# A change to a kernel

A Trainium2 kernel in Tile for eight cores. Each change is traced through the code before it is run; then its result is given, and at the end why.

## The inputs

From the reference program:

~~~python
D_MODEL = 2048
BATCH = 1
SEQ = 256
DEPTH = 1
RET_HEADS = 8
RET_DK = 128
RET_DV = 256
RET_CHUNK = 128
ROPE_BASE = 10000.0
SWA_Q_HEADS = 16
SWA_KV_HEADS = 4
SWA_HEAD_DIM = 64
SWA_WINDOW = 128
SWA_BLOCK = 128
D_FF = 5632
CONV_WIDTH = 3
RMS_EPS = 1e-6
RET_QK_W = RET_HEADS * RET_DK
RET_V_W = RET_HEADS * RET_DV
SWA_Q_W = SWA_Q_HEADS * SWA_HEAD_DIM
SWA_KV_W = SWA_KV_HEADS * SWA_HEAD_DIM
IN_WIDTHS = (RET_QK_W, RET_QK_W, RET_V_W, RET_V_W, SWA_Q_W, SWA_KV_W, SWA_KV_W, D_MODEL, D_MODEL)
IN_WIDTH = sum(IN_WIDTHS)
IN_SPLITS = tuple(int(s) for s in np.cumsum(IN_WIDTHS)[:-1])
kernel_name = "hybrid_retention_swa_sink_convffn"
_drawn_inputs = setup_float32
def setup_float32(seed: int = 0) -> dict:
    key = jax.random.key(0)
    ks = jax.random.split(key, 16)
    f = jnp.float32
    L = DEPTH
    def nrm(k, shape, scale):
        return jax.random.normal(k, shape, f) * scale
    return {
        "x": jax.random.normal(ks[0], (BATCH, SEQ, D_MODEL), f),
        "g_pre_mix": 1.0 + nrm(ks[1], (L, D_MODEL), 0.02),
        "w_in": nrm(ks[2], (L, D_MODEL, IN_WIDTH), D_MODEL ** -0.5),
        "w_ret_o": nrm(ks[3], (L, RET_V_W, D_MODEL), RET_V_W ** -0.5),
        "w_swa_o": nrm(ks[4], (L, SWA_Q_W, D_MODEL), SWA_Q_W ** -0.5),
        "w_out": nrm(ks[5], (L, D_MODEL, D_MODEL), D_MODEL ** -0.5),
        "swa_sinks": nrm(ks[6], (L, SWA_Q_HEADS), 0.5),
        "g_post_mix": 1.0 + nrm(ks[7], (L, D_MODEL), 0.02),
        "g_pre_ffn": 1.0 + nrm(ks[8], (L, D_MODEL), 0.02),
        "w_up": nrm(ks[9], (L, D_MODEL, 2 * D_FF), D_MODEL ** -0.5),
        "conv_w": nrm(ks[10], (L, CONV_WIDTH, 2 * D_FF), CONV_WIDTH ** -0.5),
        "conv_b": nrm(ks[11], (L, 2 * D_FF), 0.01),
        "w_down": nrm(ks[12], (L, D_FF, D_MODEL), D_FF ** -0.5),
        "g_post_ffn": 1.0 + nrm(ks[13], (L, D_MODEL), 0.02),
    }
def setup_float32(seed=0):
    import zlib
    import numpy as np
    out = dict(_drawn_inputs(seed))
    spreads = {}
    factors = {'swa_sinks': 5.094,
     'g_post_mix': 3.433,
     'g_pre_ffn': 3.452,
     'conv_b': 6.883,
     'g_post_ffn': 4.806}
    for name, (base, spread) in spreads.items():
        noise = np.random.default_rng([zlib.crc32(name.encode()), seed]).standard_normal(out[name].shape)
        drawn = base * np.exp(spread * noise) if base else spread * noise
        out[name] = __import__('jax').numpy.asarray(drawn.astype(out[name].dtype))
    for name, factor in factors.items():
        out[name] = (out[name] * factor).astype(out[name].dtype)
    return out
def setup_inputs():
    return {k: jnp.asarray(v).astype(jnp.bfloat16) for k, v in setup_float32(0).items()}
~~~

## The kernel

This version passes the check below.

~~~python
import ml_dtypes
import numpy as np
import concourse.bass as bass
from concourse import mybir
from concourse.replica_groups import get_hbm_peer
BF = mybir.dt.bfloat16
F32 = mybir.dt.float32
ACT = mybir.ActivationFunctionType
OP = mybir.AluOpType
AX = mybir.AxisListType
RG = [list(range(8))]
EPS = 1e-6
KT = 16
WAXES = ("core_a", "core_b", "hbm")
def input_shard_spec():
    return {
        "w_ret_o": (None, None, WAXES),
        "w_swa_o": (None, None, WAXES),
        "w_out": (None, WAXES, None),
        "w_down": (None, WAXES, None),
    }
def _tables():
    d = 128
    inv = 1.0 / (10000.0 ** (np.arange(0, d, 2, dtype=np.float64) / d))
    n = np.arange(16, dtype=np.float64)[None, :]
    a, b = 16 * inv[:, None] * n, inv[:, None] * n
    trig = np.concatenate(
        [np.concatenate([np.cos(a), f * np.sin(a), np.cos(b), f * np.sin(b)], axis=1) for f in (1.0, -1.0)], axis=0)
    lg = np.log(1.0 - 2.0 ** (-5.0 - np.arange(8, dtype=np.float64)))[None, :]
    return trig.astype(np.float32), lg.astype(np.float32)
def kernel(tc, ins, outs):
    with (
        tc.sbuf_pool(name="wp", bufs=1) as wp,
        tc.sbuf_pool(name="sb", bufs=1) as sb,
        tc.sbuf_pool(name="tp", bufs=3) as tp,
        tc.psum_pool(name="ps", bufs=4) as pm,
        tc.psum_pool(name="pb", bufs=4) as pb,
    ):
        with tc.manual_schedule():
            _body(tc, ins, outs, wp, sb, tp, pm, pb)
def _body(tc, ins, outs, wp, sb, tp, pm, pb):
    nc = tc.nc
    x = ins["x"][0]
    w_in, w_up = ins["w_in"][0], ins["w_up"][0]
    w_ret_o, w_swa_o, w_out, w_down = (ins[n][0] for n in ("w_ret_o", "w_swa_o", "w_out", "w_down"))
    out = outs[0][0]
    V, S, T, G = nc.vector, nc.scalar, nc.tensor, nc.gpsimd
    trig_n, lg_n = _tables()
    d_trig = nc.inline_tensor(trig_n, name="c_trig")
    d_lg = nc.inline_tensor(lg_n, name="c_lg")
    def mm_ps(shape, dtype=F32):
        return pm.tile(shape, dtype, name="mm", tag="mm")
    def sbt(name, shape, dtype=BF, tag=None):
        return sb.tile(shape, dtype, name=name, tag=tag or name)
    def f256(name, shape=(128, 256)):
        return tp.tile(list(shape), F32, name=name, tag="f256", bufs=9)
    def b256(name):
        return tp.tile([128, 256], BF, name=name, tag="b256", bufs=5)
    xs = [sbt(f"x{h}", [128, 2048], tag=f"row{h}") for h in range(2)]
    grow = sbt("grow", [16, 128])
    msk = sbt("msk", [128, 2, 128])
    trig = sbt("trig", [128, 2, 256], F32)
    trt = sbt("trt", [128, 4, 16], F32)
    g3 = sbt("g3", [8, 3, 256])
    idb = sbt("idb", [128, 128])
    sel = sbt("sel", [8, 16, 8])
    blk = sbt("blk", [128, 16, 8], F32)
    idf = sbt("idf", [128, 128], F32)
    ones = sbt("ones", [128, 128], F32)
    nhalf = sbt("nhalf", [128, 1], F32)
    lnb = sbt("lnb", [128, 1], F32)
    sqT, skT = sbt("sqT", [128, 256]), sbt("skT", [128, 2, 256])
    nc.sync.dma_start(out=xs[0][:], in_=x[0:128, :])
    nc.scalar.dma_start(out=grow[:], in_=ins["g_pre_mix"][0].rearrange("(k p) -> k p", p=128))
    nc.scalar.dma_start(out=trt[:], in_=d_trig[:, :].rearrange("p (t n) -> p t n", t=4))
    def keep(t, pattern, base, cm, op, fill=0.0):
        G.affine_select(out=t, in_=t, pattern=pattern, compare_op=op, fill=fill, base=base, channel_multiplier=cm)
    V.memset(idb[:], 1.0)
    keep(idb[:], [[-1, 128]], 0, 1, OP.is_equal)
    V.memset(nhalf[:], -0.5)
    V.memset(msk[:], 0.0)
    V.memset(sel[:], 1.0)
    V.memset(blk[:], 1.0 / 2048)
    V.memset(lnb[:], float(np.log(128.0 ** -0.5)))
    V.memset(skT[:], 0.0)
    V.memset(ones[:], 1.0)
    e1 = [sbt(f"e1_{h}", [128, 8, 384]) for h in range(2)]
    r1 = [sbt(f"r1_{h}", [128, 8, 256]) for h in range(2)]
    h2 = [sbt(f"h2_{h}", [128, 8, 256]) for h in range(2)]
    r2 = [t[:, :, 0:256] for t in e1]
    yo = r1
    pidg = nc.gpsimd.partition_id()
    dec = sbt("dec", [128, 256], F32)
    snk = sbt("snk", [128, 2])
    lg = sbt("lg", [128, 1], F32)
    pid = nc.sync.partition_id()
    odd, odd_v, odd_s = pid % 2, nc.vector.partition_id() % 2, nc.scalar.partition_id() % 2
    odd_t = nc.tensor.partition_id() % 2
    chain = []
    def sync_after(d, a):
        tc.add_manual_dep(d.ins, a.ins.name,
                          mybir.DependencyInfo(mybir.DependencyClass.Sync, mybir.DependencyReason.DATA),
                          reason="transfer order")
    def ld(out, in_, depth=2, after=()):
        d = nc.sync.dma_start(out=out, in_=in_)
        deps = [chain[-depth]] if depth and len(chain) >= depth else []
        for a in (*deps, *after):
            sync_after(d, a)
        chain.append(d)
        return d
    def half_off(s, odd, unit):
        return odd * unit if s == 0 else unit - odd * unit
    def cols(base, width, idx, s):
        return w_in[bass.ds(half_off(s, odd, 1024), 1024), bass.ds(idx * width + base, width)].rearrange(
            "(k p) c -> p k c", p=128)
    wx = wp.tile([128, 12288], BF, name="wx", tag="wx")
    wy = wp.tile([128, 12288], BF, name="wy", tag="wy")
    wa0 = wx[:, 0:8192].rearrange("p (k c) -> p k c", k=8)
    w_ro = wp.tile([128, 16, 256], BF, name="w_ro")
    w_so = wp.tile([128, 8, 256], BF, name="w_so")
    w_o = wp.tile([128, 2, 2048], BF, name="w_o")
    kvh = pid // 2
    w_sq, w_kv, w_k, w_q = wa0[:, :, 0:256], wa0[:, :, 256:384], wa0[:, :, 384:640], wa0[:, :, 640:896]
    w_vs, w_g, w_gr, w_gs = (t.rearrange("p (k c) -> p k c", k=16) for t in (
        wx[:, 8192:12288], wy[:, 0:4096], wy[:, 4096:8192], wy[:, 8192:12288]))
    for s in range(2):
        nc.sync.dma_start(out=xs[1][:, s * 1024:(s + 1) * 1024], in_=x[128:256, bass.ds(half_off(s, odd, 1024), 1024)])
        if s == 0:
            ld(w_sq, cols(6144, 256, kvh, 0), 0)
            ld(wa0[:, :, 256:320], cols(7168, 64, kvh, 0), 0)
            ld(wa0[:, :, 320:384], cols(7424, 64, kvh, 0), 0)
    ld(w_k, cols(1024, 256, kvh, 0), 0)
    ld(w_q, cols(0, 256, kvh, 0), 4)
    for base, w in ((2048, w_vs), (4096, w_g), (7680, w_gr), (9728, w_gs)):
        for s in range(2):
            ld(w[:, s * 8:s * 8 + 8, :], cols(base, 256, pid, s), 2 if base < 6144 else 3)
    sd = nc.sync.dma_start
    crow = sbt("crow", [44, 128])
    consts, crows = [], []
    gb = sbt("gb", [128, 3, 256])
    gpost, gpre, gpost2 = (gb[:, i, :] for i in range(3))
    for i, n in enumerate(("g_post_mix", "g_pre_ffn", "g_post_ffn")):
        sd(out=g3[:, i, :], in_=ins[n][0].rearrange("(g c) -> g c", c=256))
    xr = [sbt(f"xr{h}", [128, 256]) for h in range(2)]
    for h in range(2):
        consts.append(lambda h=h: sd(out=xr[h][:], in_=x[bass.ds(pid * 16 + h * 128, 16), :].rearrange(
            "a (g c) -> a g c", g=8)))
    for src, nj, o in ((ins["conv_w"][0], 3, 0), (ins["conv_b"], 1, 33)):
        for s in range(2):
            r0 = o + s * 5 * nj
            crows.append(lambda src=src, nj=nj, s=s, r0=r0: nc.gpsimd.dma_start(
                out=crow[r0:r0 + 5 * nj, :],
                in_=src[:, bass.ds(pidg * 704 + 5632 * s, 640)].rearrange("j (b p) -> j b p", p=128)))
            r1_ = o + 10 * nj
            crows.append(lambda src=src, nj=nj, s=s, r0=r1_: nc.gpsimd.dma_start(
                out=crow[r0:r0 + nj, s * 64:s * 64 + 64], in_=src[:, bass.ds(pidg * 704 + 5632 * s + 640, 64)]))
    def some_consts(n):
        for _ in range(min(n, len(consts))):
            consts.pop(0)()
    for k0 in (0, 8):
        ld(w_ro[:, k0:k0 + 8, :], w_ret_o[k0 * 128:(k0 + 8) * 128, :].rearrange("(k p) c -> p k c", p=128), 3)
    def out_loads(after):
        ld(w_so[:], w_swa_o.rearrange("(k p) c -> p k c", p=128), 3, after)
        for kb in range(2):
            ld(w_o[:, kb, :], w_out[kb * 128:(kb + 1) * 128, :], 3)
    w_u, w_d = [None] * 2, [None] * 3
    def ffn_loads():
        for i in range(2):
            c0, n = (0, 384)[i], (384, 320)[i]
            t = wp.tile([128, 12288], BF, name=f"w_u{i}", tag=("wx", "wy")[i])
            w_u[i] = t = t[:].rearrange("p (k s c) -> p k s c", k=KT, s=2)
            for s in (1, 0):
                for k0 in range(0, KT, 4):
                    yield lambda **kw: ld(
                        t[:, k0:k0 + 4, s, 0:n],
                        w_up[k0 * 128:(k0 + 4) * 128, bass.ds(pid * 704 + (5632 * s + c0), n)].rearrange(
                            "(k p) c -> p k c", p=128), **{"depth": 3, **kw})
        for i in range(3):
            t = w_d[i] = wp.tile([128, 2, 2048], BF, name=f"w_d{i}", tag=f"w_d{i}")
            for j in range(2):
                r0 = (2 * i + j) * 128
                if (i, j) != (2, 1):
                    yield lambda **kw: ld(t[:, j, :], w_down[r0:r0 + 128, :], **kw)
                else:
                    for q in range(2):
                        yield lambda **kw: ld(t[q * 64:q * 64 + 64, 1, 0:1024],
                                              w_down[r0:r0 + 64, q * 1024:(q + 1) * 1024], **kw)
    ffn_ld = ffn_loads()
    def load_more(n, after=(), **kw):
        for i in range(n):
            f = next(ffn_ld, None)
            if f is not None:
                f(after=after if i == 0 else (), **kw)
    hT = [sbt(f"hT{h}", [128, KT, 128]) for h in range(2)]
    rbc = sbt("rbc", [128, 256], F32)
    trg = sbt("trg", [128, 2, 256], F32)
    gcol = sbt("gcol", [128, 16], F32)
    rstd, rstdh, rstd8, ssx = (sbt(n, [128, 2], F32) for n in ("rstd", "rstdh", "rstd8", "ss_"))
    ssx = sbt("ssx", [128, 3], F32)
    snkf = sbt("snkf", [128, 2], F32)
    snd = [sbt(f"snd{h}", [128, 384]) for h in range(2)]
    s0, s1 = sbt("s0", [128, 256]), sbt("s1", [128, 128])
    vv = [sbt(f"vv{h}", [128, 256]) for h in range(2)]
    sv = [sbt(f"sv{h}", [128, 2, 64]) for h in range(2)]
    thg = [sbt(f"thg{n}", [128, 2, 2, 128], F32) for n in range(2)]
    def exch(cc, i, dst, src, **kw):
        inc = cc.remote_dma_broadcast_einops(dst, src, remote_sem=cc.sems[i], **kw)
        cc.wait_inc(cc.sems[i], inc, acquire=[dst])
    def allgather(cc, i, dst, src):
        exch(cc, i, dst[:], src[:], repeat="R p f -> S p R f")
    def scatter(cc, sems, dst, src, h):
        exch(cc, sems[h], dst[:, :, h * 128:(h + 1) * 128],
             src[:, h * 1024:(h + 1) * 1024].rearrange("p (g c) -> p g c", g=8), rearrange="R (S a) g c -> S (a g) R c")
    def half_cols(w, nb):
        h, q = nb // 2, nb % 2
        return w.rearrange("p (g h c) -> p h g c", h=2, c=128)[:, h, 4 * q:4 * q + 4, :]
    fillers = []
    def fill(n):
        while n > 0 and fillers:
            try:
                n -= next(fillers[0])
            except StopIteration:
                fillers.pop(0)
    def drain(g):
        for _ in g:
            pass
        if g in fillers:
            fillers.remove(g)
    prcv = sbt("prcv", [128, 4, 256])
    def half_proj(p, w, h):
        for b in range(w.shape[2] // 128):
            for k in range(8):
                T.matmul(p[:, b, h * 128:(h + 1) * 128], w[:, k, b * 128:(b + 1) * 128], hT[h][:, k, :],
                         start=(k == 0), stop=(k == 7))
    def pair_ps():
        return pb.tile([128, 2, 256], F32, name="hp", tag="big")
    def to_peer(psnd, p, i):
        S.copy(psnd[:, i:i + 1, :], p[:, bass.ds(1 - odd_s, 1), :])
    def own_sum(p, i, t=None):
        t = f256("ps") if t is None else t
        V.tensor_tensor(t[:].unsqueeze(1), p[:, bass.ds(odd_v, 1), :], prcv[:, i:i + 1, :], OP.add)
        return t
    def pair_send(cc, psnd, i, lo, hi):
        for arm in tc.SwitchCoreId([mybir.EngineType.Pool], n=128):
            peer = get_hbm_peer(arm.pa)
            cc.remote_dma(prcv[:, lo:hi, :], psnd[:, lo:hi, :], remote_sem=cc.sems[i], pid=peer.peer_pid,
                          routing_id=peer.peer_routing_id, dma_engine_mask=peer.peer_dma_mask)
        cc.wait_inc(cc.sems[i], 16, acquire=[prcv[:, lo:hi, :]])
    def gates(n, s):
        w = (w_gr, w_gs)[s]
        p = pb.tile([128, 2, 128], F32, name="gp", tag="big")
        for b in range(2):
            for k in range(KT):
                T.matmul(p[:, b, :], w[:, k, b * 128:(b + 1) * 128], hT[n][:, k, :],
                         start=(k == 0), stop=(k == KT - 1))
                if (b, k) != (1, KT - 1):
                    yield 1
        gt = f256("gt", (128, 2, 128))
        V.tensor_tensor(gt[:], p[:], rbc[:, n * 128:(n + 1) * 128].unsqueeze(1).to_broadcast([128, 2, 128]), OP.mult)
        S.activation(thg[n][:, s], gt[:], ACT.Tanh, scale=0.5)
        yield 1
    def rope(p, name):
        a, b = f256("rope_a"), f256("rope_b")
        G.tensor_tensor(a[:], p[:], trg[:, 0, :], OP.mult)
        V.tensor_tensor(b[0:64, :], p[64:128, :], trg[64:128, 1, :], OP.mult)
        V.tensor_tensor(b[64:128, :], p[0:64, :], trg[0:64, 1, :], OP.mult)
        q = sbt(name, [128, 256])
        V.tensor_tensor(q[:], a[:], b[:], OP.add)
        return q
    sw = {}
    def swa_scores(n):
        nk = 128 * (n + 1)
        p = mm_ps([128, 2, 256])
        for j in range(2):
            T.matmul(p[:, j, 0:nk], sqT[:, n * 128:(n + 1) * 128], skT[:, j, 0:nk], start=True, stop=True)
        mk = msk[:].rearrange("p a n -> p (a n)")[:, 256 - nk:256].unsqueeze(1).to_broadcast([128, 2, nk])
        sc = tp.tile([128, 2, 256], F32, name="sc", tag="sm", bufs=4)
        V.scalar_tensor_tensor(sc[:, :, 0:nk], p[:, :, 0:nk], rstd8[:, n:n + 1], mk, OP.mult, OP.add)
        sw[n] = dict(nk=nk, sc=sc)
    def swa_max(n):
        s = sw[n]
        nk, sc = s["nk"], s["sc"]
        m, d, nm = (tp.tile([128, 2], F32, name=i) for i in ("m", "d", "nm"))
        V.tensor_reduce(m[:], sc[:, :, 0:nk], AX.X, OP.max)
        V.tensor_tensor(m[:], m[:], snkf[:], OP.max)
        V.tensor_scalar(nm[:], m[:], -1.0, None, OP.mult)
        V.tensor_tensor(d[:], snkf[:], m[:], OP.subtract)
        e = tp.tile([128, 2, 256], F32, name="e", tag="sm", bufs=4)
        sm, es = (tp.tile([128, 2], F32, name=i) for i in ("smx", "es"))
        for j in range(2):
            S.activation(e[:, j, 0:nk], sc[:, j, 0:nk], ACT.Exp, bias=nm[:, j:j + 1], accum_out=sm[:, j:j + 1])
        S.activation(es[:], d[:], ACT.Exp)
        s.update(e=e, sm=sm, es=es)
    def swa_norm(n):
        s = sw[n]
        nk, e, sm, es = s["nk"], s["e"], s["sm"], s["es"]
        V.tensor_tensor(sm[:], sm[:], es[:], OP.add)
        V.reciprocal(sm[:], sm[:])
        pp = tp.tile([128, 2, 256], BF, name="pp", tag="smb", bufs=4)
        for j in range(2):
            V.tensor_scalar(pp[:, j, 0:nk], e[:, j, 0:nk], sm[:, j:j + 1], None, OP.mult)
        s["pp"] = pp
    def swa_trans(n):
        pp = sw[n]["pp"]
        pt = mm_ps([128, 2, 2, 128], BF)
        for j in range(2):
            for c in range(n + 1):
                T.transpose(pt[:, j, c, :], pp[:, j, c * 128:(c + 1) * 128], idb[:])
        pT = tp.tile([128, 2, 2, 128], BF, name="pT", tag="smb", bufs=4)
        S.copy(pT[:, :, 0:n + 1, :], pt[:, :, 0:n + 1, :])
        sw[n]["pT"] = pT
    def swa_out(n):
        pT = sw[n]["pT"]
        po = mm_ps([128, 2, 128])
        for j in range(2):
            for c in range(n + 1):
                T.matmul(po[:, j, :], sv[c][:].rearrange("p a c -> p (a c)"), pT[:, j, c, :],
                         start=(c == 0), stop=(c == n))
        S.copy(snd[n][0:64, 256:384], po[0:64, 0, :])
        S.copy(snd[n][64:128, 256:384], po[64:128, 1, :])
    rt_ = {}
    def ret_gate(n):
        p = mm_ps([128, 256])
        for k in range(KT):
            T.matmul(p[:], hT[n][:, k, :], w_g[:, k, :], start=(k == 0), stop=(k == KT - 1))
        th, g2 = f256("th"), f256("g2")
        S.activation(th[:], p[:], ACT.Tanh, scale=rstdh[:, n:n + 1])
        V.scalar_tensor_tensor(g2[:], th[:], 1.0, p[:], OP.add, OP.mult)
        rt_.setdefault(n, {}).update(g2=g2)
    def ret_out(n):
        po = mm_ps([128, 256])
        if n == 0:
            T.matmul(po[:], s0[:, 0:128], vv[0][:], start=True, stop=True)
        else:
            T.matmul(po[:], s0[:, 128:256], vv[0][:], start=True, stop=False)
            T.matmul(po[:], s1[:], vv[1][:], start=False, stop=True)
        ss = tp.tile([128, 1], F32, name="ss")
        jk = b256("jk")
        S.activation(jk[:], po[:], ACT.Square, accum_out=ss[:])
        V.tensor_scalar(ss[:], ss[:], 1.0 / 256, EPS, OP.mult, OP.add)
        G.tensor_tensor(ss[:], ss[:], nhalf[:], OP.pow)
        rt_.setdefault(n, {}).update(po=po, ss=ss)
    def ret_scale(n):
        r = rt_[n]
        ss = r["ss"]
        V.tensor_tensor(ss[:], ss[:], rstdh[:, n:n + 1], OP.mult)
        rt = b256("rt")
        V.scalar_tensor_tensor(rt[:], r["po"][:], ss[:], r["g2"][:], OP.mult, OP.mult)
        r["rt"] = rt
    def ret_trans(n):
        rt = rt_[n]["rt"]
        pt = mm_ps([128, 2, 128], BF)
        for c in range(2):
            T.transpose(pt[:, c, :], rt[:, c * 128:(c + 1) * 128], idb[:])
        marks[f"snd{n}"] = V.tensor_copy(snd[n][:, 0:256], pt[:].rearrange("p a c -> p (a c)"))
    mxs, marks = {}, {}
    def mix_in(n):
        pr = mm_ps([128, 2, 128])
        for b in range(2):
            for k in range(16):
                T.matmul(pr[:, b, :], w_ro[:, k, b * 128:(b + 1) * 128],
                         e1[n][:, k // 2, (k % 2) * 128:(k % 2 + 1) * 128], start=(k == 0), stop=(k == 15))
                if (b, k) != (1, 15):
                    yield 1
        m1 = f256("m1", (128, 2, 128))
        V.scalar_tensor_tensor(m1[:], thg[n][:, 0], 1.0, pr[:], OP.add, OP.mult)
        yield 1
        mxs[n] = mx = tp.tile([128, 2, 128], BF, name="mx", tag="b256", bufs=5)
        m2 = f256("m2", (128, 2, 128))
        for b in range(2):
            psw = mm_ps([128, 128])
            for k in range(8):
                T.matmul(psw[:], w_so[:, k, b * 128:(b + 1) * 128],
                         e1[n][:, k, 256:384], start=(k == 0), stop=(k == 7))
                if k < 7:
                    yield 1
            V.scalar_tensor_tensor(m2[:, b], thg[n][:, 1, b], 1.0, psw[:], OP.add, OP.mult)
            V.tensor_tensor(mx[:, b], m1[:, b], m2[:, b], OP.add)
            yield 1
    def mix_out(cc, n):
        mx = mxs[n]
        part = sbt(f"part{n}", [128, 2048], tag=f"row{n}")
        jobs = [(nb, i) for nb in range(4) for i in range(2)]
        pws = {}
        def mm(j, kb):
            nb, i = j
            if j not in pws:
                pws[j] = pb.tile([128, 2, 128], F32, name="big", tag="big")
            T.matmul(pws[j][:], mx[:, kb, :], half_cols(w_o[:, kb, :], nb)[:, i * 2:i * 2 + 2, :],
                     start=(kb == 0), stop=(kb == 1))
        for j in jobs[:3]:
            mm(j, 0)
        for j in jobs:
            nb, i = j
            if j not in pws:
                mm(j, 0)
            mm(j, 1)
            o = part[:, (nb * 4 + i * 2) * 128:(nb * 4 + i * 2 + 2) * 128].rearrange("p (g c) -> p g c", c=128)
            if i == 0:
                V.tensor_scalar(o, pws[j][:], 0.5, None, OP.mult)
            else:
                marks[f"ev{n}{nb}"] = S.activation(o, pws[j][:], ACT.Copy, scale=0.5)
            if nb % 2 and i:
                scatter(cc, (2 + 2 * n, 3 + 2 * n), r1[n], part, nb // 2)
            yield
    blkm = blk[:].rearrange("p a g -> p (a g)")
    def rowsum(src):
        py = mm_ps([128, 256])
        for r in range(8):
            T.matmul(py[:], idb[:], src[:, r, :], start=(r == 0), stop=(r == 7))
        return py
    def rowstat(src, on_dve=False):
        jk = b256("jk2")
        ss = tp.tile([128, 1], F32, name="ss2")
        rs = tp.tile([128, 1], F32, name="rs2")
        if on_dve:
            V.scalar_tensor_tensor(jk[:], src, 1.0, src, OP.mult, OP.mult, accum_out=ss[:])
        else:
            S.activation(jk[:], src, ACT.Square, accum_out=ss[:])
        yield rs
        pss = mm_ps([128, 1])
        T.matmul(pss[:], blkm, ss[:], start=True, stop=True)
        V.tensor_scalar(rs[:], pss[:], EPS, None, OP.add)
        G.tensor_tensor(rs[:], rs[:], nhalf[:], OP.pow)
        yield rs
    x2 = [sbt(f"x2_{n}", [128, 256], F32) for n in range(2)]
    def norm1(cc, n):
        py = rowsum(r1[n])
        st = rowstat(py[:])
        next(st)
        t = f256("t1")
        V.tensor_tensor(t[:], py[:], gpost, OP.mult)
        yield
        rs = next(st)
        yield
        V.scalar_tensor_tensor(x2[n][:], t[:], rs[:], xr[n][:], OP.mult, OP.add)
        st = rowstat(x2[n][:], True)
        next(st)
        yield
        rs = next(st)
        yield
        hh = b256("hh")
        V.scalar_tensor_tensor(hh[:], x2[n][:], rs[:], gpre, OP.mult, OP.mult)
        yield
        pt = mm_ps([128, 2, 128], BF)
        for c in range(2):
            T.transpose(pt[:, c, :], hh[:, c * 128:(c + 1) * 128], idb[:])
        s2 = sbt(f"s2_{n}", [128, 256])
        marks[f"ag{n}"] = (V.tensor_copy if n else S.copy)(
            s2[:].rearrange("p (b g a) -> p b g a", b=2, g=8), pt[:].rearrange("p b (a g) -> p b g a", g=8))
        allgather(cc, 6 + n, h2[n], s2)
        yield
    ust = sbt("us", [128, 11, 258], tag="us")
    us = [ust[:, b, :] for b in range(11)]
    aT = [sbt(f"aT{h}", [128, 6, 128]) for h in range(2)]
    cc_ = sbt("ccol", [128, 44], F32)
    warm = sbt("warm", [128, 1], F32)
    eps = sbt("eps", [128, 1], F32)
    G.memset(eps[:], EPS)
    def ccol(j, b):
        if b < 10:
            c = (j * 5 if j < 3 else 33) + b % 5 + (b // 5) * (15 if j < 3 else 5)
        else:
            c = 30 + j if j < 3 else 43
        return cc_[:, c:c + 1]
    cvs, pend, hold = {}, [], [False]
    def later(f):
        pend.append(f)
        if not hold[0]:
            let_go()
    def let_go(n=99):
        for _ in range(min(n, len(pend))):
            pend.pop(0)()
    def up_block(n, b):
        if b < 10:
            c = b % 5
            w = w_u[c // 3][:, :, b // 5, c % 3 * 128:c % 3 * 128 + 128]
        else:
            w = w_u[1].rearrange("p k s c -> p k (s c)")[:, :, 256:384]
        p = pb.tile([128, 128], F32, name="up", tag="big")
        for k in range(KT):
            g, cb_ = k // 2, k % 2
            T.matmul(p[:], w[:, k], h2[n][:, :, cb_ * 128 + g * 16:cb_ * 128 + g * 16 + 16],
                     start=(k == 0), stop=(k == KT - 1))
            if k == 7:
                yield
        o = n * 128
        S.copy(us[b][:, o + 2:o + 130], p[:])
        c0, c1, c2 = (tp.tile([128, 128], F32, name=i, tag="f128", bufs=16) for i in ("c0", "c1", "c2"))
        S.activation(c0[:], p[:], ACT.Identity, scale=ccol(2, b), bias=ccol(3, b))
        cvs[n, b] = c2
        def conv():
            V.scalar_tensor_tensor(c1[:], us[b][:, o + 1:o + 129], ccol(1, b), c0[:], OP.mult, OP.add)
            V.scalar_tensor_tensor(c2[:], us[b][:, o:o + 128], ccol(0, b), c1[:], OP.mult, OP.add)
        later(conv)
    def glu(n, b):
        m = 128 if b < 5 else 64
        if b < 5:
            cg, cv = cvs[n, b + 5][:], cvs[n, b][:]
        else:
            cv, cg = cvs[n, 10][0:64, :], cvs[n, 10][64:128, :]
        ge = tp.tile([128, 128], F32, name="ge", tag="f128", bufs=16)
        def f():
            S.activation(ge[0:m, :], cg, ACT.Gelu_apprx_tanh)
            for r in range(0, 128, m):
                V.tensor_tensor(aT[n][r:r + m, b, :], ge[0:m, :], cv, OP.mult)
        later(f)
    def up(n, *bs):
        for b in bs:
            g = b if isinstance(b, tuple) else (b,)
            for c in (*(b + 5 for b in g if b < 5), *(10 if b == 5 else b for b in g)):
                yield from up_block(n, c)
                if c < 5 or c == 10:
                    glu(n, min(c, 5))
                yield
    def run(g, n=99):
        for _ in range(n):
            try:
                next(g)
            except StopIteration:
                return
    pds = {}
    class FfnDown:
        def __init__(self, n):
            self.n, self.pws, self.left = n, {}, {}
            pds[n] = sbt(f"pard{n}", [128, 2048], tag=f"row{n}")
        def mm(self, j, kb):
            n, (nb, i) = self.n, j
            first = j not in self.pws
            if first:
                self.pws[j] = (pm if nb == 3 and i is not None else pb).tile(
                    [128, 512 if i is None else 256], F32, name="big", tag="mm" if nb == 3 and i is not None else "big")
                self.left[j] = 6
            self.left[j] -= 1
            r = i if i is not None else nb if n else nb // 2
            p = slice(r * 64, r * 64 + 64) if kb == 5 else slice(0, 128)
            w = w_d[kb // 2][p, kb % 2, 0:1024] if kb == 5 else w_d[kb // 2][:, kb % 2, r * 1024:(r + 1) * 1024]
            if n == 0:
                w = w[:, nb % 2 * 512:nb % 2 * 512 + 512].rearrange("p (g c) -> p g c", c=128)
            else:
                w = w.rearrange("p (g h c) -> p h g c", h=2, c=128)
                w = w[:, 0] if i is None else w[:, 1, :, (nb - 2) * 64:(nb - 1) * 64]
            T.matmul(self.pws[j][:].rearrange("p (g c) -> p g c", c=w.shape[2]), aT[n][p, kb, :], w,
                     start=first, stop=self.left[j] == 0)
        def go(self, js, kbs):
            for j in js:
                for kb in kbs:
                    self.mm(j, kb)
        def evict(self, *js):
            for e, (nb, i) in zip((S.copy, V.tensor_copy) * 2, js):
                o = nb * 512 + 256 * (i or 0)
                pw = self.pws[nb, i]
                marks["down"] = e(pds[self.n][:, o:o + pw.shape[1]], pw[:])
    late = []
    def norm2(c2_, n):
        ss = tp.tile([128, 3], F32, name="ssh")
        rs = tp.tile([128, 1], F32, name="rs2")
        t = f256("t1")
        jk = b256("jk2")
        cuts = [0, 128, 192, 256] if n else [0, 128, 256]
        last = len(cuts) - 2
        def add_up(h):
            T.matmul(pss[:], blkm, ss[:, h:h + 1], start=(h == 0), stop=(h == last))
        for h, c in enumerate(slice(*c) for c in zip(cuts, cuts[1:])):
            if n == 0:
                py = ysum[:, c]
            else:
                py = mm_ps([128, c.stop - c.start])
                for r in range(8):
                    T.matmul(py[:], idb[:], r2[n][:, r, c], start=(r == 0), stop=(r == 7))
                py = py[:]
            S.activation(jk[:, c], py, ACT.Square, accum_out=ss[:, h:h + 1])
            V.tensor_tensor(t[:, c], py, gpost2[:, c], OP.mult)
            if h == 0:
                pss = mm_ps([128, 1])
            if 0 < h < last:
                add_up(h - 1)
            yield
        add_up(last - 1)
        add_up(last)
        o = sbt(f"o_{n}", [128, 256])
        if n == 0:
            V.tensor_scalar(rs[:], pss[:], EPS, None, OP.add)
            G.tensor_tensor(rs[:], rs[:], nhalf[:], OP.pow)
            yield
            V.scalar_tensor_tensor(o[:], t[:], rs[:], x2[n][:], OP.mult, OP.add)
        else:
            S.activation(rs[:], pss[:], ACT.Sqrt, bias=eps[:])
            V.reciprocal(rs[:], rs[:])
            V.scalar_tensor_tensor(o[:], t[:], rs[:], x2[n][:], OP.mult, OP.add)
        og = out[n * 128:(n + 1) * 128, :].rearrange("(r a) (g c) -> (a g) r c", a=16, g=8)
        step = 128 if n == 0 else 32
        for i in range(128 // step):
            ps = slice(i * step, (i + 1) * step)
            exch(c2_, 4 + n + i, yo[n][ps], o[ps], repeat="R p f -> S p R f")
            if n:
                (nc.scalar if i % 2 == 0 else nc.sync).dma_start(out=og[ps], in_=yo[n][ps])
            else:
                late.append(lambda: sync_after(sd(out=og[ps], in_=yo[n][ps]), marks["down"]))
        yield
    with tc.collective(replica_groups=RG, sems=10, shared_outs=[t[:] for t in (*e1, *r1, *h2, prcv)]) as cc:
        nc.gpsimd.dma_start(out=lg[:], in_=d_lg[0, bass.ds(pidg, 1)].partition_broadcast(128))
        nc.gpsimd.dma_start(out=snk[:], in_=ins["swa_sinks"][0, bass.ds(pidg * 2, 2)].partition_broadcast(128))
        V.tensor_copy(idf[:], idb[:])
        G.iota(dec[:], [[1, 256]], base=0, channel_multiplier=-1, allow_small_or_imprecise_dtypes=True)
        keep(msk[:, 0, :], [[1, 128]], 0, -1, OP.is_gt, -1e30)
        keep(msk[:, 1, :], [[-1, 128]], 0, 1, OP.is_ge, -1e30)
        def outer(i, j):
            return [trt[:, a, :].unsqueeze(2 if a < 2 else 1).to_broadcast([128, 16, 16]) for a in (i, j)]
        warm_ps = mm_ps([128, 128])
        for i in range(20):
            T.matmul(warm_ps[:], idb[:], idb[:], start=True, stop=True)
        for t, pairs, op in ((0, ((0, 2), (1, 3)), OP.subtract), (1, ((1, 2), (0, 3)), OP.add)):
            u = [f256("tg", (128, 16, 16)) for _ in pairs]
            for v, p in zip(u, pairs):
                G.tensor_tensor(v[:], *outer(*p), OP.mult)
            G.tensor_tensor(trig[:, t, :].rearrange("p (i j) -> p i j", i=16), u[0][:], u[1][:], op)
        junk = sbt("junk", [128, 2048], tag="us")
        def stat(h):
            V.tensor_scalar(rstd[:, h:h + 1], ssx[:, h:h + 1], 1.0 / 2048, EPS, OP.mult, OP.add)
            G.tensor_tensor(rstd[:, h:h + 1], rstd[:, h:h + 1], nhalf[:], OP.pow)
        S.activation(junk[:], xs[0][:], ACT.Square, accum_out=ssx[:, 0:1])
        S.activation(junk[:, 0:1024], xs[1][:, 0:1024], ACT.Square, accum_out=ssx[:, 1:2])
        S.activation(dec[:], dec[:], ACT.Exp, scale=lg[:], bias=lnb[:])
        S.activation(junk[:, 1024:2048], xs[1][:, 1024:2048], ACT.Square, accum_out=ssx[:, 2:3])
        keep(dec[:], [[1, 256]], 0, -1, OP.is_ge)
        pg = mm_ps([128, 16], BF)
        T.transpose(pg[:], grow[:], idb[0:16, 0:16])
        V.tensor_copy(gcol[:], pg[:])
        def x_trans(h, s):
            pt = mm_ps([128, 8, 128], BF)
            for j in range(8):
                c = s * 1024 + j * 128
                T.transpose(pt[:, j, :], xs[1][:, c:c + 128] if h else
                            xs[0][:, bass.ds(half_off(s, odd_t, 1024) + j * 128, 128)], idb[:])
            V.tensor_tensor(hT[h][:, s * 8:s * 8 + 8, :], pt[:],
                            gcol[:, bass.ds(half_off(s, odd_v, 8), 8)].unsqueeze(2).to_broadcast([128, 8, 128]), OP.mult)
        x_trans(0, 0)
        x_trans(1, 0)
        x_trans(0, 1)
        stat(0)
        keep(blk[:], [[-8, 16], [0, 8]], 0, 1, OP.is_ge)
        keep(blk[:], [[8, 16], [0, 8]], 7, -1, OP.is_ge)
        keep(sel[:], [[0, 16], [1, 8]], 0, -1, OP.is_equal)
        psnd = sbt("psnd", [128, 4, 256], tag="us")
        psq, pk, pq = pair_ps(), pair_ps(), pair_ps()
        pkv = mm_ps([128, 1, 256])
        half_proj(psq, w_sq, 0)
        half_proj(psq, w_sq, 1)
        half_proj(pkv, w_kv, 0)
        half_proj(pkv, w_kv, 1)
        x_trans(1, 1)
        V.tensor_tensor(ssx[:, 1:2], ssx[:, 1:2], ssx[:, 2:3], OP.add)
        stat(1)
        half_proj(pk, w_k, 0)
        to_peer(psnd, psq, 0)
        S.copy(psnd[:, 1:2, :], pkv[:])
        pair_send(cc, psnd, 8, 0, 2)
        for f in crows[:4]:
            f()
        half_proj(pk, w_k, 1)
        to_peer(psnd, pk, 2)
        half_proj(pq, w_q, 0)
        for h in range(2):
            dg = tp.tile([128, 128], F32, name="dg", tag="f128", bufs=16)
            V.tensor_scalar(dg[:], idf[:], rstd[:, h:h + 1], None, OP.mult)
            pr_ = mm_ps([128, 128])
            T.matmul(pr_[:], ones[:], dg[:], start=True, stop=True)
            S.copy(rbc[:, h * 128:(h + 1) * 128], pr_[:])
        V.tensor_scalar(rstdh[:], rstd[:], 0.5, None, OP.mult)
        V.tensor_scalar(rstd8[:], rstd[:], 0.125, None, OP.mult)
        V.tensor_tensor(trg[:], trig[:], rbc[:].unsqueeze(1).to_broadcast([128, 2, 256]), OP.mult)
        V.tensor_copy(snkf[:], snk[:])
        half_proj(pq, w_q, 1)
        to_peer(psnd, pq, 3)
        pair_send(cc, psnd, 9, 2, 4)
        own_sum(psq, 0, sqT)
        kvs = b256("kvs")
        V.tensor_tensor(kvs[:].unsqueeze(1), pkv[:], prcv[:, 1:2, :], OP.add)
        G.tensor_tensor(skT[64:128, 1, :], kvs[0:64, :], rbc[0:64, :], OP.mult)
        for f in crows[4:]:
            f()
        V.tensor_tensor(skT[0:64, 0, :], kvs[0:64, :], rbc[0:64, :], OP.mult)
        def vs_gen(h):
            p = mm_ps([128, 256])
            for k in range(KT):
                T.matmul(p[:], hT[h][:, k, :], w_vs[:, k, :], start=(k == 0), stop=(k == KT - 1))
                if k == 7:
                    yield
            S.activation(vv[h][:], p[:], ACT.Copy, scale=rstd[:, h:h + 1])
            yield
        vs0, vs1 = vs_gen(0), vs_gen(1)
        fillers += [gates(0, 0), gates(0, 1), gates(1, 0), gates(1, 1)]
        run(vs0)
        swa_scores(0)
        swa_max(0)
        run(vs1)
        kT = rope(own_sum(pk, 2), "kT")
        qT = rope(own_sum(pq, 3), "qT")
        swa_norm(0)
        ret_gate(0)
        fill(12)
        p = mm_ps([128, 256])
        T.matmul(p[:], kT[:, 0:128], qT[:], start=True, stop=True)
        V.tensor_tensor(s0[:], p[:], dec[:], OP.mult)
        p = mm_ps([128, 128])
        T.matmul(p[:], kT[:, 128:256], qT[:, 128:256], start=True, stop=True)
        V.tensor_tensor(s1[:], p[:], dec[:, 0:128], OP.mult)
        fill(16)
        swa_trans(0)
        ret_out(0)
        for h in range(2):
            p = mm_ps([128, 64], BF)
            T.transpose(p[:], kvs[64:128, h * 128:(h + 1) * 128], idb[64:128, 64:128])
            V.tensor_scalar(sv[h][:], p[:].unsqueeze(1).to_broadcast([128, 2, 64]), rstd[:, h:h + 1], None, OP.mult)
        fill(8)
        swa_out(0)
        ret_scale(0)
        swa_scores(1)
        fill(20)
        ret_trans(0)
        allgather(cc, 0, e1[0], snd[0])
        out_loads([marks["snd0"]])
        some_consts(2)
        swa_max(1)
        ret_gate(1)
        swa_norm(1)
        fill(28)
        ret_out(1)
        swa_trans(1)
        ret_scale(1)
        load_more(2)
        m0 = mix_in(0)
        run(m0, 16)
        swa_out(1)
        run(m0, 16)
        ret_trans(1)
        allgather(cc, 1, e1[1], snd[1])
        run(m0)
        pgb = pb.tile([128, 2, 256], F32, name="gb2", tag="big")
        T.matmul(pgb[:], sel[:].rearrange("p a g -> p (a g)"), g3[:, 0:2, :], start=True, stop=True)
        S.copy(gb[:, 0:2, :], pgb[:])
        fill(16)
        fillers.append(mix_in(1))
        mo = mix_out(cc, 0)
        run(mo)
        load_more(6, [marks["ev03"]])
        n1, mo = norm1(cc, 0), mix_out(cc, 1)
        fill(24)
        run(n1, 1)
        fill(10)
        run(n1, 1)
        S.activation(warm[:], nhalf[:], ACT.Gelu_apprx_tanh)
        run(n1, 1)
        fill(28)
        run(n1, 2)
        fill(20)
        run(n1)
        load_more(1, [marks["ag0"]])
        fill(200)
        pc = mm_ps([128, 44], BF)
        T.transpose(pc[:], crow[:], idb[0:44, 0:44])
        V.tensor_copy(cc_[:], pc[:])
        pgb = mm_ps([128, 256])
        T.matmul(pgb[:], sel[:].rearrange("p a g -> p (a g)"), g3[:, 2, :], start=True, stop=True)
        S.copy(gpost2, pgb[:])
        run(mo)
        load_more(7, [marks["ev13"]])
        V.memset(ust[:, :, 0:2], 0.0)
        n1 = norm1(cc, 1)
        u = up(0, 0, 1, 2, (3, 4), 5)
        run(u, 6)
        hold[0] = True
        run(n1, 1)
        run(u, 1)
        run(n1, 2)
        run(u, 2)
        let_go(1)
        run(u, 2)
        run(n1, 2)
        run(u, 2)
        let_go(1)
        run(u, 1)
        run(n1)
        load_more(99, [marks["ag1"]], depth=4)
        G.tensor_copy(w_u[1][:, :, 0, 320:384], w_u[1][:, :, 1, 256:320])
        some_consts(99)
        let_go()
        hold[0] = False
        run(u)
        run(up(1, 0, 1))
        dn = FfnDown(0)
        js = [(b, None) for b in (0, 2, 1, 3)]
        dn.go(js, range(3))
        dn.go(js, (3, 4))
        dn.go(js, (5,))
        dn.evict(*js)
    ysum = sbt("ysum", [128, 256])
    with tc.collective(replica_groups=RG, sems=10, shared_ins=[pds[0][:]],
                       shared_outs=[t[:] for t in (*e1, *r1, ysum)]) as cc:
        inc = cc.remote_dma_broadcast_einops(ysum[:], pds[0][:], remote_sem=cc.sems[0], local_sem=cc.sems[1],
                                             reduce="R (S a) (g c) -> S (a g) c", op=OP.add, sizes=dict(g=8))
        cc.wait_inc(cc.sems[1], nc.gpsimd.remote_dma_broadcast_local_sem_inc, acquire=[ysum[:]],
                    block_collective=True)
        cc.wait_inc(cc.sems[0], inc, acquire_for_writing=[pds[0][:]])
        u = up(1, 2, 3, 4, 5)
        run(u, 11)
        n2 = norm2(cc, 0)
        run(n2, 2)
        run(u, 2)
        run(n2, 1)
        run(u, 2)
        run(n2)
        run(u)
        dn = FfnDown(1)
        js = [(0, None), (1, None)]
        j2 = [[(b, 0), (b, 1)] for b in (2, 3)]
        dn.go(js, range(4))
        dn.go(js, (4,))
        dn.go(js + j2[0] + j2[1], (5,))
        dn.evict(*js)
        S.activation(warm[:], eps[:], ACT.Sqrt)
        scatter(cc, (2, 3), r2[1], pds[1], 0)
        for q in range(2):
            dn.go(j2[q], range(5))
            dn.evict(*j2[q])
            exch(cc, (3, 9)[q], r2[1][:, :, 128 + q * 64:192 + q * 64],
                 pds[1][:, 1024 + q * 512:1536 + q * 512].rearrange("p (g c) -> p g c", g=8),
                 rearrange="R (S a) g c -> S (a g) R c")
        late.pop()()
        run(norm2(cc, 1))
~~~

## The check

Each version is built for the chip and then run in the instruction-level simulator with its race detector on. The run must end, and the outputs must be finite and agree with the reference within bounds. A version can fail by a data race, a semaphore race, a deadlock, NaN or inf, wrong values, a read of memory that it has not written, or a refusal by the build. The simulator fills memory that was never written with NaN and refuses most reads of bytes that still belong to an earlier tile. Tile gives a tile its slot at its first write; tiles of one tag take their slots in the order in which the code first writes them, while other ready work may be reordered; a deadlock over slots is found when the kernel is built.

## Change 1, to the kernel above

~~~diff
--- before.py
+++ after.py
@@ -95,7 +95,6 @@
     lg = sbt("lg", [128, 1], F32)
     pid = nc.sync.partition_id()
     odd, odd_v, odd_s = pid % 2, nc.vector.partition_id() % 2, nc.scalar.partition_id() % 2
-    odd_t = nc.tensor.partition_id() % 2
     chain = []
     def sync_after(d, a):
         tc.add_manual_dep(d.ins, a.ins.name,
@@ -129,7 +128,7 @@
             ld(w_sq, cols(6144, 256, kvh, 0), 0)
             ld(wa0[:, :, 256:320], cols(7168, 64, kvh, 0), 0)
             ld(wa0[:, :, 320:384], cols(7424, 64, kvh, 0), 0)
-    ld(w_k, cols(1024, 256, kvh, 0), 0)
+            ld(w_k, cols(1024, 256, kvh, 0), 0)
     ld(w_q, cols(0, 256, kvh, 0), 4)
     for base, w in ((2048, w_vs), (4096, w_g), (7680, w_gr), (9728, w_gs)):
         for s in range(2):
@@ -477,7 +476,8 @@
             w = w_u[c // 3][:, :, b // 5, c % 3 * 128:c % 3 * 128 + 128]
         else:
             w = w_u[1].rearrange("p k s c -> p k (s c)")[:, :, 256:384]
-        p = pb.tile([128, 128], F32, name="up", tag="big")
+        spare = n == 1 and b in (2, 3, 7)
+        p = (pm if spare else pb).tile([128, 128], F32, name="up", tag="mm" if spare else "big")
         for k in range(KT):
             g, cb_ = k // 2, k % 2
             T.matmul(p[:], w[:, k], h2[n][:, :, cb_ * 128 + g * 16:cb_ * 128 + g * 16 + 16],
@@ -608,8 +608,9 @@
         def outer(i, j):
             return [trt[:, a, :].unsqueeze(2 if a < 2 else 1).to_broadcast([128, 16, 16]) for a in (i, j)]
         warm_ps = mm_ps([128, 128])
-        for i in range(20):
+        for i in range(26):
             T.matmul(warm_ps[:], idb[:], idb[:], start=True, stop=True)
+        odd_t = T.partition_id() % 2
         for t, pairs, op in ((0, ((0, 2), (1, 3)), OP.subtract), (1, ((1, 2), (0, 3)), OP.add)):
             u = [f256("tg", (128, 16, 16)) for _ in pairs]
             for v, p in zip(u, pairs):
@@ -622,7 +623,6 @@
         S.activation(junk[:], xs[0][:], ACT.Square, accum_out=ssx[:, 0:1])
         S.activation(junk[:, 0:1024], xs[1][:, 0:1024], ACT.Square, accum_out=ssx[:, 1:2])
         S.activation(dec[:], dec[:], ACT.Exp, scale=lg[:], bias=lnb[:])
-        S.activation(junk[:, 1024:2048], xs[1][:, 1024:2048], ACT.Square, accum_out=ssx[:, 2:3])
         keep(dec[:], [[1, 256]], 0, -1, OP.is_ge)
         pg = mm_ps([128, 16], BF)
         T.transpose(pg[:], grow[:], idb[0:16, 0:16])
@@ -642,6 +642,7 @@
         keep(blk[:], [[-8, 16], [0, 8]], 0, 1, OP.is_ge)
         keep(blk[:], [[8, 16], [0, 8]], 7, -1, OP.is_ge)
         keep(sel[:], [[0, 16], [1, 8]], 0, -1, OP.is_equal)
+        junk2 = sbt("junk2", [128, 1024], tag="aT0")
         psnd = sbt("psnd", [128, 4, 256], tag="us")
         psq, pk, pq = pair_ps(), pair_ps(), pair_ps()
         pkv = mm_ps([128, 1, 256])
@@ -649,12 +650,13 @@
         half_proj(psq, w_sq, 1)
         half_proj(pkv, w_kv, 0)
         half_proj(pkv, w_kv, 1)
+        to_peer(psnd, psq, 0)
+        S.copy(psnd[:, 1:2, :], pkv[:])
+        half_proj(pk, w_k, 0)
         x_trans(1, 1)
+        S.activation(junk2[:], xs[1][:, 1024:2048], ACT.Square, accum_out=ssx[:, 2:3])
         V.tensor_tensor(ssx[:, 1:2], ssx[:, 1:2], ssx[:, 2:3], OP.add)
         stat(1)
-        half_proj(pk, w_k, 0)
-        to_peer(psnd, psq, 0)
-        S.copy(psnd[:, 1:2, :], pkv[:])
         pair_send(cc, psnd, 8, 0, 2)
         for f in crows[:4]:
             f()
@@ -725,25 +727,26 @@
         swa_max(1)
         ret_gate(1)
         swa_norm(1)
-        fill(28)
+        fill(16)
         ret_out(1)
         swa_trans(1)
         ret_scale(1)
         load_more(2)
         m0 = mix_in(0)
-        run(m0, 16)
+        run(m0, 24)
         swa_out(1)
-        run(m0, 16)
+        run(m0, 8)
         ret_trans(1)
         allgather(cc, 1, e1[1], snd[1])
         run(m0)
         pgb = pb.tile([128, 2, 256], F32, name="gb2", tag="big")
         T.matmul(pgb[:], sel[:].rearrange("p a g -> p (a g)"), g3[:, 0:2, :], start=True, stop=True)
         S.copy(gb[:, 0:2, :], pgb[:])
-        fill(16)
+        fill(10)
+        mo = mix_out(cc, 0)
+        for _ in mo:
+            fill(2)
         fillers.append(mix_in(1))
-        mo = mix_out(cc, 0)
-        run(mo)
         load_more(6, [marks["ev03"]])
         n1, mo = norm1(cc, 0), mix_out(cc, 1)
         fill(24)
@@ -823,7 +826,7 @@
         scatter(cc, (2, 3), r2[1], pds[1], 0)
         for q in range(2):
             dn.go(j2[q], range(5))
-            dn.evict(*j2[q])
+            dn.evict(*(j2[q] if q == 0 else j2[q][::-1]))
             exch(cc, (3, 9)[q], r2[1][:, :, 128 + q * 64:192 + q * 64],
                  pds[1][:, 1024 + q * 512:1536 + q * 512].rearrange("p (g c) -> p g c", g=8),
                  rearrange="R (S a) g c -> S (a g) R c")
~~~

### Trace

1. Hunks in order.
 a. `odd_t` at the top is removed (a PE register value).
 b. `ld(w_k, ...)` moves into the `if s == 0` branch (sync queue, `wx`).
 c. `up_block` takes `p` from `pm`/"mm" for n=1, b in (2, 3, 7).
 d. Warm-up matmuls go from 20 to 26; `odd_t = T.partition_id() % 2` is set after them.
 e. The third Square into `junk` (tag "us") is removed.
 f. `junk2` [128,1024] BF appears under tag "aT0".
 g. `to_peer(psnd, psq, 0)`, the `pkv` copy and `half_proj(pk, w_k, 0)` move ahead of `x_trans(1, 1)`; the Square into `junk2` follows it.
 h. `fill(28)` becomes 16; `run(m0, 16)` twice becomes 24 and 8; `fill(16)` becomes 10; `mix_out(cc, 0)` is stepped with `fill(2)`.
 i. The last `evict` takes its pair in reverse.

2. `odd_t`. The only reader is `xs[0][:, bass.ds(half_off(s, odd_t, 1024) + j * 128, 128)]` in `x_trans`. It is a variable of `_body`, looked up at call time, and the first call `x_trans(0, 0)` comes after the new assignment. It is still the tensor engine's own id, used by a tensor-engine instruction. Closed.

3. `w_k`. The `chain` list was w_sq, two kv loads, w_k, w_q, and still is, because the `xs[1]` loads never enter `chain`. `w_q` with depth 4 still depends on `chain[-4]`, which is w_sq. The second half of `xs[1]` is now issued after w_k. Its readers are `x_trans(1, 1)` and the Square, both traced to its write by Tile. Nothing loses a wait.

4. `junk2` and "aT0". Could `aT[0]`, whose tile() call comes first, own the slot when `junk2` is written? Slots go at first write. `aT[0]` is first written in `glu(0, 0)`, far later, and `junk2` has no access after its Square. So the order is junk2, then aT[0], with the vector engine's write waiting on the scalar engine's release. Tag "us" becomes junk (two Squares), psnd, ust; psnd's first write follows both Squares on the scalar engine. Closed by `V.tensor_tensor(aT[n][r:r + m, b, :], ...)` being the first write of `aT[0]`.

5. `ssx[:, 2:3]`. It is now written by `S.activation(junk2[:], xs[1][:, 1024:2048], ..., accum_out=ssx[:, 2:3])`. The next line adds it into column 1, then `stat(1)` runs. The first reads of `rstd[:, 1:2]` are in the `dg` loop, later. Shapes agree: 1024 columns in, 1024 out. Written before read.

6. Space, since the slot for "aT0" grows from 1536 to 2048 bytes. With tiles rounded to 32 bytes per partition:
 - `wp`: 24576·2 + 8192 + 4096 + 8192 + 24576 = 94208.
 - `tp`: 9216 + 2560 + 8192 + 4096 + 8192 + 864 = 33120.
 - `sb` after the change: rows, constants and sq/sk 16448; e1, r1, h2 28672; dec, snk, lg 1088; crow, gb, xr 2816; hT 8192; rbc, trg, gcol 3136; statistics 192; snd, s0, s1, vv, sv 3840; thg and prcv 6144; q/k 1024; s2 and x2 3072; us 5696; aT 3584; ccol, warm, eps 256; o 1024; ysum 512. That is 85696.

 The total is 213024, against 208 KiB = 212992.

7. Step 6 counts 32 bytes for the tile "ss_", whose name `ssx` is rebound at once, so it is never written. A slot comes at the first write, so it takes none, and the total is 212992: exactly at the bound. Without rounding of the small tiles the total is about a KiB lower. The Trainium skill's SBUF page gives the usable size only as about 208 KiB after the descriptor scratch. The sum shows no overflow, but leaves a residual risk of a build refusal.

8. Reordered projections. `half_proj(pk, w_k, 0)` reads `hT[0][:, k, :]` for k in 0..7, which `x_trans(0, 0)` wrote. First writes in "mm" stay warm_ps, pg, three pt, pkv, fourth pt: pkv is held, the others are drained by the vector engine, so at most two are live. "big" holds psq, pk, pq as before. `psnd[:, 0:2]` is filled by both scalar copies before `pair_send(cc, psnd, 8, 0, 2)`. The send still follows `stat(1)` on Pool, identically on every core, so the peers meet.

9. Filler counts. Each `gates` yields 31 + 1 = 32, four give 128. Before `ret_out(1)` the count is 12 + 16 + 8 + 20 + 16 = 72, so both gates(0, ·) have ended at 64 and `thg[0]` is written before `mix_in(0)` reads it. `m0` takes 24 + 8 = 32 steps: all of `pr` and m1, before `ret_trans(1)`. In between, `swa_out(1)` needs one "mm" slot beside pr; ret_out's `po` was freed by `ret_scale(1)`. Four slots suffice.

10. Slots of "big" in `mix_out(cc, 0)`. Does the open gate tile block it? `fill(10)` brings the count to 82, with gates(1, 0) open at step 18: one slot. `gb2` is freed by `S.copy(gb[:, 0:2, :], pgb[:])`. `for j in jobs[:3]` opens three, total four. Job 0 closes and is evicted; job 3 then takes a drained job slot. A middle trip, job 4, reuses another. After yields 1 to 7 the count is 84, 86, ..., 96, so gates(1, 0) ends after yield 7; after yield 8 gates(1, 1) takes a slot freed by completed jobs. At most four are live and every eviction is already emitted. No cycle.

11. The tail of the fillers: 98 + 24 + 10 + 28 + 20 = 180, while gates plus `mix_in(1)` (32 + 16 = 48) need 176. So all is finished before `load_more(1, [marks["ag0"]])` starts `w_u1` in "wy", whose old readers are the gates and `ret_gate`. Pieces 3 to 8 loaded by `load_more(6, ...)` go to "wx". `mxs[1]` exists before `run(mo)`, and `marks["ev03"]` is set by job (3, 1) in the exhausted loop.

12. `spare`. `up(1, 2, 3, 4, 5)` runs blocks 7, 2, 8, 3, 9, 4, 10. Blocks 7, 2, 3 take "mm", read by a copy and an activation each, then are freed. `run(u, 11)` is five blocks and a half, so all three are complete before `norm2(cc, 0)` takes `pss`. Later "mm" holds the two (3, i) tiles, evicted before `norm2(cc, 1)`. A [128,128] F32 tile fits one bank, and the group starts with k == 0.

13. Reversed `evict`. Offsets come from each pair: (3, 1) writes 1792:2048 by the scalar engine, (3, 0) writes 1536:1792 by the vector engine, both before the `exch` reading 1536:2048. `marks["down"]` is still a vector copy. `late` uses it only to order an output transfer. Warm-up at 26 only repeats a start/stop matmul.

14. Weighing. No ordering, slot or value fault was found. The riskiest new access is `junk2` in "aT0", closed by aT[0]'s much later first write; the extra 512 bytes leave a small chance of a refusal by the build. Forecast: the version passes.

Verdict before the run: it passes the check (chance of passing: 83 in 100).

### Result

The version was refused by the build.

~~~text
ValueError: Not enough space for pool "tp" with 32.34375 kb per partition, max_allocated=0 in MemoryType.SB. There was 32.15625 kb per partition left
Pool allocated at kernel.py:44
~~~

## Trying a fix

The message says that pool "tp" needs 32.34375 KiB, 33120 bytes per partition, with 32.15625 KiB, 32928 bytes, left: 192 short. Step 6 gives "tp" the same 33120. Its total passes 212992 by only 32, and step 7 argues those away; the remaining 160 bytes are not identified by the printed lines. "tp" is unchanged. What change 1 adds is `junk2 = sbt("junk2", [128, 1024], tag="aT0")`: 2048 bytes in a slot that `aT[0]`, [128, 6, 128] in bf16, made 1536. Those 512 bytes turn 320 spare into 192 missing. A repair can give `junk2` an idle slot that already holds 2048 bytes. Tag "thg0" does: `thg[0]`, [128, 2, 2, 128] in F32, is exactly 2048 and first written by the Tanh in `gates(0, 0)`, after the Square. Dropping the dead "ss_" would return only 32.

~~~diff
--- before.py
+++ after.py
@@ -643,5 +643,5 @@
         keep(blk[:], [[8, 16], [0, 8]], 7, -1, OP.is_ge)
         keep(sel[:], [[0, 16], [1, 8]], 0, -1, OP.is_equal)
-        junk2 = sbt("junk2", [128, 1024], tag="aT0")
+        junk2 = sbt("junk2", [128, 1024], tag="thg0")
         psnd = sbt("psnd", [128, 4, 256], tag="us")
         psq, pk, pq = pair_ps(), pair_ps(), pair_ps()
~~~

"aT0" returns to 1536 bytes and "thg0" stays at 2048, so "tp" should find 33440 bytes for its 33120. The slot passes from `junk2` to `thg[0]`: the Square and the later Tanh are both scalar instructions, written in that order, and nothing reads `junk2`, so no slot cycle arises. The remaining risk is a fault elsewhere in change 1 that the refusal hid, such as a race or a slot deadlock; steps 8 to 13 found none. Chance of passing: 88 in 100.

The patched version passed the check.

The patched version passed: the pools fit again, and `junk2` and `thg[0]` can share "thg0". The patch cures the fault for the check and gives up no hunk of change 1. `thg[0]` now also waits for the Square's release, which precedes its Tanh on the scalar engine anyway. "thg1", equally large and written later, would serve too. No hunk was run alone, and the patched version was not run on a chip.

## Why change 1 failed

The rule is Tile's: tiles of one tag share slots sized to the largest of them, whichever tile is live. A pool's space is reserved while the pool is open, here for the whole kernel, so a brief scratch costs its slot's growth throughout. Before the change, the Square's scratch lay in `junk`, in tag "us", whose slot is already 5696 bytes for `ust`, so it cost nothing. "tp" is only the pool whose request no longer fits.

On a chip. The build refuses this version, so no program exists and nothing reaches a chip.

The trace in hindsight. Step 7 went wrong. Step 6 had found the place and added correctly: its total was already over the bound.

Step 7 then removed the 32 bytes of "ss_" by applying the first-write rule for slots to the space a pool reserves. No printed line shows that. It also suggested that unrounded small tiles would save about a KiB, although Tile pads SBUF allocations; the 864 bytes of small tiles inside the confirmed request of "tp" refute it.

It noted that the Trainium skill's SBUF page says only about 208 KiB, yet took a total exactly at that figure to show no overflow, and step 14 carried this on as only a small chance of a refusal. By the message, the room for these pools comes to 94208 + 85696 + 32928 = 212832 on step 6's counts, below 208 KiB. Adding 512 bytes to a nearly full memory, with the count over the line, pointed to a refusal before the run. The pass of the patched version, which takes back only that growth, bears this out. It also bears out step 4's reading that slots go at first write, here for "thg0" in place of "aT0".

A smaller slip, without bearing on the result, is in step 8: it has the vector engine drain every "mm" tile but `pkv`, while `warm_ps` is read by no engine and is free after its last matmul.

To carry over. When a scratch tile joins a smaller tag in a nearly full SBUF, charge the growth of the slot to its largest tile and add the pools with 32-byte padding. If that sum lands at or above the approximate 208 KiB, forecast a refusal rather than looking for bytes to subtract. A sum just below it is not safe either: here the room was 160 bytes less than that figure on step 6's counts.
